# A change to a kernel

A Trainium2 kernel in raw Bass. Each change is traced through the code before it is run; then its result is given, and at the end why.

## The inputs

From the reference program:

~~~python
D_MODEL = 1024
BATCH = 1
SEQ = 512
DEPTH = 2
GLA_HEADS = 4
GLA_DK = 64
GLA_DV = 128
GLA_GATE_RANK = 16
GLA_TAU = 16.0
GLA_CHUNK = 64
MLSTM_HEADS = 4
MLSTM_DH = 128
MLSTM_CONV = 4
MLSTM_CHUNK = 64
SB_HEADS = 8
SB_DH = 64
SB_BLOCK = 128
DIL_PAIRS = ((128, 1), (512, 4), (2048, 16))
DIL_HEADS_PER_GROUP = 4
DIL_DH = 64
DIL_HEADS = len(DIL_PAIRS) * DIL_HEADS_PER_GROUP
N_REL_BUCKETS = 32
REL_MAX_DIST = 2048
D_FF = ((8 * D_MODEL + 3 * 256 - 1) // (3 * 256)) * 256
LN_EPS = 1e-5
RES_ALPHA = (2 * DEPTH) ** 0.25
OUT_BETA = (8 * DEPTH) ** -0.25
ADA_SCALE = 0.1
NEG_INF = -1e30
N_EVEN = (DEPTH + 1) // 2
N_ODD = DEPTH // 2
GLA_QK = GLA_HEADS * GLA_DK
GLA_V = GLA_HEADS * GLA_DV
ML_W = MLSTM_HEADS * MLSTM_DH
AB_SPLITS = (GLA_QK, GLA_QK, GLA_V, GLA_V, GLA_GATE_RANK, 2 * ML_W, ML_W, MLSTM_HEADS, MLSTM_HEADS, ML_W)
AB_IN = sum(AB_SPLITS)
AB_OUT = GLA_V + ML_W
SB_W = SB_HEADS * SB_DH
DIL_W = DIL_HEADS * DIL_DH
CD_IN = sum(CD_SPLITS)
def setup_inputs(seed: int = 0) -> dict:
    key = jax.random.key(seed)
    ks = jax.random.split(key, 22)
    nrm = lambda k, shape, s: jax.random.normal(k, shape, jnp.float32) * s
    d = D_MODEL
    return {
        'x': nrm(ks[0], (BATCH, SEQ, d), 1.0),
        'c': nrm(ks[1], (BATCH, d), 1.0),
        'ada_w': nrm(ks[2], (DEPTH, d, 6 * d), ADA_SCALE * d ** -0.5),
        'ada_b': nrm(ks[3], (DEPTH, 6 * d), 0.01),
        'ln_g': 1.0 + nrm(ks[4], (DEPTH, 2, d), 0.02),
        'ln_b': nrm(ks[5], (DEPTH, 2, d), 0.02),
        'ab_w_in': nrm(ks[6], (N_EVEN, d, AB_IN), d ** -0.5),
        'gla_wa_up': nrm(ks[7], (N_EVEN, GLA_GATE_RANK, GLA_QK), GLA_GATE_RANK ** -0.5),
        'gla_ba': nrm(ks[8], (N_EVEN, GLA_QK), 0.1),
        'gla_norm_g': 1.0 + nrm(ks[9], (N_EVEN, GLA_V), 0.02),
        'ml_conv_w': nrm(ks[10], (N_EVEN, MLSTM_CONV, 2 * ML_W), MLSTM_CONV ** -0.5),
        'ml_conv_b': nrm(ks[11], (N_EVEN, 2 * ML_W), 0.01),
        'ml_b_i': nrm(ks[12], (N_EVEN, MLSTM_HEADS), 0.1),
        'ml_b_f': jnp.linspace(3.0, 6.0, MLSTM_HEADS)[None, :] + nrm(ks[13], (N_EVEN, MLSTM_HEADS), 0.1),
        'ml_norm_g': 1.0 + nrm(ks[14], (N_EVEN, ML_W), 0.02),
        'ab_w_out': nrm(ks[15], (N_EVEN, AB_OUT, d), OUT_BETA * AB_OUT ** -0.5),
        'cd_w_in': nrm(ks[16], (N_ODD, d, CD_IN), d ** -0.5),
        'rel_bias': nrm(ks[17], (N_REL_BUCKETS, DIL_HEADS), 0.5),
        'cd_w_out': nrm(ks[18], (N_ODD, CD_OUT, d), OUT_BETA * CD_OUT ** -0.5),
        'ffn_w1': nrm(ks[19], (DEPTH, d, D_FF), d ** -0.5),
        'ffn_w3': nrm(ks[20], (DEPTH, d, D_FF), d ** -0.5),
        'ffn_w2': nrm(ks[21], (DEPTH, D_FF, d), OUT_BETA * D_FF ** -0.5),
    }
def setup_inputs(seed=0):
    import zlib
    import numpy as np
    out = dict(_drawn_inputs(seed))
    spreads = {}
    factors = {'ada_b': 4.543,
     'gla_wa_up': 3.403,
     'gla_ba': 8.0,
     'gla_norm_g': 141.75,
     'ml_conv_b': 8.0,
     'ml_b_i': 200.0,
     'ml_norm_g': 155.636,
     'rel_bias': 4.95}
    for name, (base, spread) in spreads.items():
        noise = np.random.default_rng([zlib.crc32(name.encode()), seed]).standard_normal(out[name].shape)
        drawn = base * np.exp(spread * noise) if base else spread * noise
        out[name] = jnp.asarray(drawn.astype(out[name].dtype))
    for name, factor in factors.items():
        out[name] = (out[name] * factor).astype(out[name].dtype)
    return out
~~~

## The kernel

This version passes the check below. Parts that the changes do not touch are left out, as marked.

~~~python
from contextlib import ExitStack
import numpy as np
import concourse.bass as bass
from concourse import mybir
ALU = mybir.AluOpType
ACT = mybir.ActivationFunctionType
F32 = mybir.dt.float32
F32R = mybir.dt.float32r
U32 = mybir.dt.uint32
P = 128
D = 1024
S = 512
KC = D // P
TB = S // P
# ... lines 15 to 18 left out
ALPHA = 4 ** 0.25
# ... lines 20 to 22 left out
SLOT = 1024
RAW = 4
RING = 4
# ... lines 26 to 76 left out
SLOTS, N_USED = slot_table()
# ... lines 78 to 94 left out
C_IDENT, C_ONE, C_ZERO, C_KEEP, C_DROP, C_TRI, C_ONES = 0, 128, 129, 130, 258, 386, 514
# ... lines 96 to 114 left out
V_C = 0
V_ADAB = V_C + KC
# ... lines 117 to 128 left out
def build_program(nc, wstream, astream, xT, vecs, const, const0, wa_up, dsel, rel, ln_rows, out):
    ctx = ExitStack()
    sems = {}
    def sem(name):
        if name not in sems:
            sems[name] = ctx.enter_context(nc.semaphore(name))
        return sems[name]
    place = [16512]
    def at(name, shape, dt=F32, offset=None):
        size = int(np.prod(shape[1:])) * 4
        size = (size + 31) // 32 * 32
        if offset is None:
# ... lines 141 to 147 stand in the diff
    raw = at("raw", [P, RAW, SLOT])
    w_hi = at("w_hi", [P, RING, SLOT], F32R)
    w_lo = at("w_lo", [P, RING, SLOT], F32R)
    ada_raw_at = place[0]
    ada_raw = at("ada_raw", [P, 2, SLOT])
    ada_acc = at("ada_acc", [P, SLOT])
# ... lines 154 to 157 left out
    mod = at("mod", [P, 12, KC])
    scl = at("scl", [P, 4, KC])
    bia = at("bia", [P, 4, KC])
    gate1 = at("gate1", [P, 4, KC])
    stats = at("stats", [P, 16, 6])
    mv = at("mv", [P, 16, 2])
    rstd = at("rstd", [P, 16])
    stats2 = at("stats2", [P, 16, 6])
    mv2 = at("mv2", [P, 16, 2])
    cols = at("cols", [P, 6, 16])
    vec_eps = at("vec_eps", [P, 1])
    nmr = at("nmr", [P, TB])
# ... lines 170 to 172 left out
    def ar(name, shape, col, dt=F32):
        assert arena + (col + int(np.prod(shape[1:]))) * 4 <= 229344, (name, arena)
        return at(name, shape, dt, offset=arena + 4 * col)
    hid_hi = ar("hid_hi", [P, FC, S], 0, F32R)
    hid_lo = ar("hid_lo", [P, FC, S], FC * S, F32R)
    gate_mixer = ar("gate_mixer", [P, D], 8192)
    ln_rows2 = ar("ln_rows2", [P, 2, D], 9216)
# ... lines 180 to 186 stand in the diff
    vb = ar("vb", [P, TB, 4, 129], 6144)
    qk = ar("qk", [P, KC, S], 8208)
# ... lines 189 to 224 left out
    ps = ctx.enter_context(nc.psum_tensor("ps", [P, 8, S], F32))
    psf = ps[:].rearrange("p b n -> p (b n)")
    ident = cst[:, C_IDENT:C_IDENT + P]
    one_col = cst[:, C_ONE:C_ONE + 1]
    zero_col = cst[:, C_ZERO:C_ZERO + 1]
    H_BASE = {"in": 0, "cat0": 8, "norm0": 16, "norm1": 32, "cat1": 48, "norm2": 54, "norm3": 0}
# ... lines 231 to 234 left out
    def use(name, free, last_slot=None, own=1):
# ... lines 236 to 250 left out
    def group(name, free0, free1):
        use(name, free0, last(name), own=2)
        use(name + "+", free1, last(name))
# ... lines 254 to 264 left out
    for norm in range(4):
# ... lines 266 to 299 left out
    def tile_of(n, width=P):
        return slice(n * width, (n + 1) * width)
    eps_col = vec_eps[:]
    GLA_BANK = (4, 5, 6, 7)
    O_BANK = (4, 5, 6, 4)
# ... lines 305 to 317 left out
    def v_src(name, tb):
        part, b = (name, tb) if tb < 2 else (name + "+", tb - 2)
        bank = ps[:, pair(part) + b, :]
# ... lines 321 to 330 left out
        h, part = score_step(s)
# ... lines 332 to 340 left out
    def skew_rows(eng):
        eng.dma_start(bass.AP(skew.tensor, 0, [[P * SKEW, 12], [SKEW + 1, P], [1, F_LEN]]),
                      bass.AP(f_dram.tensor, 0, [[F_LEN, 12], [0, P], [1, F_LEN]])).then_inc(sem("skewed"), 16)
    def load_bias(eng):
        for col, g, n in ((0, 1, P), (P, 2, P), (2 * P, 0, 2 * P)):
            eng.dma_start(bt[:, :, col:col + n], skew.rearrange("(h g) q x -> g q h x", g=3)[g][:, :, P - 1:P - 1 + n]
# ... lines 347 to 352 stand in the diff
        return psf[:, 2 * S * tb:2 * S * (tb + 1)]
# ... lines 354 to 360 stand in the diff
        if name not in OUT_K:
            return wstream[STAGES[name][0] + i]
        panel_size = len(panel_slots(OUT_K[name])) * P * SLOT
        start = (STAGES[name + "0"][0] + i // 4) * P * SLOT + i % 4 * 256
        return bass.AP(wstream.tensor, start, [[SLOT, P], [panel_size, 4], [1, 256]])
# ... lines 366 to 372 stand in the diff
        sp.dma_start(vec[:], vecs).then_inc(sem("in_vec"), 16)
        for q in range(4):
# ... lines 375 to 378 left out
            if q == 3:
                sp.dma_start(x_in[:, 0:4, :], xT[0:4 * P].rearrange("(k p) t -> p k t", p=P)).then_inc(sem("in_x0"), 16)
        sp.dma_start(raw[:, 0, :], wstream[0]).then_inc(sem("raw_landed0"), 16)
        sp.dma_start(x_in[:, 4:8, :], xT[4 * P:].rearrange("(k p) t -> p k t", p=P)).then_inc(sem("in_x1"), 16)
# ... lines 383 to 394 left out
        def gate_out(i):
            sp.wait_ge(sem("gate_ready"), i + 1)
            sp.dma_start(bass.AP(row_dram.tensor, (6 + i) * D, [[1, P], [P, KC]]), gate1[:, i, :],
# ... lines 398 to 404 stand in the diff
        def load_ada(i):
# ... lines 406 to 408 left out
        s0 = SLOTS["ffn0"][0]
# ... lines 410 to 467 left out
        for i in range(FC):
# ... lines 469 to 471 left out
            if i == 8:
                sp.wait_ge(sem("slot_done"), d1)
                gate_in(3)
# ... lines 475 to 481 stand in the diff
        def split(s, slot):
# ... lines 483 to 485 left out
        assert RAW == RING
        with pool.Fori(0, N_USED // RING) as i:
# ... lines 488 to 492 left out
    def _(act):
        done = [0]
        def to_hi(s, slot, wait_free=True):
            act.wait_ge(sem(f"raw_landed{slot}"), 16 + 16 * (s // RAW) if isinstance(s, int) else 4 * s + (16 - 4 * slot))
            if wait_free:
                act.wait_ge(sem("slot_done"), s - RING + 1)
            nc.scalar.activation(w_hi[:, slot, :], raw[:, slot, :], ACT.Copy).then_inc(sem("w_hi_ready"), 1)
        def hi_until(n):
            for s in range(done[0], min(n, N_USED)):
                to_hi(s, s % RING, s >= RING)
            done[0] = max(done[0], min(n, N_USED))
        def ahead(name):
            hi_until(SLOTS[name][0] + SLOTS[name][1] + RING - 1)
        def hi_of_chunk(e, n):
            act.wait_ge(sem("h_tmp_ready"), e + 1)
            nc.scalar.activation(h_hi[:, n, :], tmp[:, e % 2, :], ACT.Copy).then_inc(sem("h_hi_ready"), 1)
# ... lines 509 to 512 left out
        for n in range(KC):
            hi_of_chunk(H_BASE["in"] + n, n)
# ... lines 515 to 524 stand in the diff
                wait_full(act, part, 0)
# ... lines 526 to 533 stand in the diff
        nc.scalar.activation(rows[:, 1, :], rows[:, 1, :], ACT.Ln, bias=1.0).then_inc(sem("row_act"), 1)
        ahead("va")
# ... lines 536 to 540 left out
        for p in range(2):
            act.wait_ge(step, p + 1)
            nc.scalar.activation(t1[:, p, :], t1[:, p, :], ACT.Ln, bias=1.0).then_inc(step, 1)
        for p in range(2):
            act.wait_ge(prep, 2 * p + 6)
            nc.scalar.activation(t1[:, p, :], scan_b[:, p, :], ACT.Exp, scale=1 / TAU).then_inc(step, 1)
            nc.scalar.activation(dec[:, p, :], scan_b[:, p, CHUNK - 1::CHUNK], ACT.Exp, scale=1 / TAU)
            nc.scalar.activation(t3[:, p, :], scan_b[:, p, :], ACT.Exp, scale=-1 / TAU).then_inc(step, 1)
        for p in range(2):
            act.wait_ge(prep, p + 9)
            nc.scalar.activation(t2[:, p, :], t2[:, p, :], ACT.Exp, scale=1 / TAU).then_inc(step, 1)
# ... lines 552 to 554 left out
        nc.scalar.activation(em_col, ps[:, 6, 16:32], ACT.Exp, scale=-1.0).then_inc(sem("em_ready"), 1)
        for p in range(4):
            name = f"qkb{p}"
            ahead(name)
            for b in range(2):
# ... lines 560 to 565 left out
                nc.scalar.activation(q_raw[:, ch % CONV_RING, 3:3 + S], ps[:, pair(name) + b, :], ACT.Copy).then_inc(sem("conv_in"), 1)
# ... lines 567 to 570 left out
            if p == 0:
                for k in range(2):
                    act.wait_ge(sem("kd_full"), k + 1)
                    nc.scalar.activation(kdt[:, :, k, :], ps[:, 4 + k, :].rearrange("q (t d) -> q t d", t=TB), ACT.Copy
                                         ).then_inc(sem("kd_ready"), 1)
# ... lines 576 to 581 stand in the diff
                wait_full(act, part, b)
                nc.scalar.activation(og[:, tb, col:col + S], ps[:, pair(part) + b, :], func).then_inc(sem(f"{name}_ready"), 1)
            if name == "ra":
                act.wait_ge(sem("o_done"), TB)
                nc.scalar.activation(cols[:, 5, :], mv[:, :, 1], ACT.Sqrt, bias=eps_col).then_inc(sem("std_gla"), 1)
        def ml_weights(h):
# ... lines 588 to 592 left out
            for j in range(TB):
                bias = a_col[:, j * 4 + h:j * 4 + h + 1]
# ... lines 595 to 614 left out
        nc.scalar.activation(cols[:, 2, :], num[:, :, :, 128].rearrange("q h t -> q (h t)"), ACT.Abs).then_inc(sem("den_abs"), 1)
        act.wait_ge(sem("ml_var"), 1)
        nc.scalar.activation(cols[:, 4, :], cols[:, 4, :], ACT.Sqrt, bias=eps_col).then_inc(sem("ml_std"), 1)
# ... lines 618 to 626 stand in the diff
            def normalize(tb):
# ... lines 628 to 634 stand in the diff
            if following is None:
                normalize(3)
                return
            n0 = SLOTS[following][0]
            hi_until(n0 + 1)
# ... lines 640 to 649 left out
        def ffn(layer):
# ... lines 651 to 653 left out
            def step(j, first=False):
                for s in (4,) if first else (3, 4):
                    to_hi(4 * j + (s0 + s), (s0 + s) % RING)
                for b in range(2):
                    act.wait_ge(*((sem("bank_full"), 2 * j + f0) if b == 0 else (sem("slot_done"), 4 * j + (s0 + 2))))
                    if first:
                        act.wait_ge(sem("h_ready"), H_BASE[f"norm{2 * layer}"] + 2 * KC)
# ... lines 661 to 665 left out
                for b in range(2):
                    act.wait_ge(sem("prod_ready"), 2 * j + (FC * layer + 1 + b))
                    dst = hid_hi[:, b, :] if first else hid_hi[:, bass.ds(2 * j + b, 1), :].rearrange("p o t -> p (o t)")
                    nc.scalar.activation(dst, tmp[:, b, :], ACT.Copy).then_inc(sem("hid_hi_ready"), 1)
# ... lines 670 to 676 left out
        def qk_panel(part):
# ... lines 678 to 686 left out
            nc.scalar.activation(o, src, ACT.Copy, scale=0.125 if name[0] == "q" else 1.0).then_inc(sem("qk1_act"), 1)
        for part in ("qc0", "qc1", "kc0", "kc1"):
# ... lines 689 to 695 left out
        def sb_first(h):
# ... lines 697 to 703 left out
            nc.scalar.activation(a[:], a[:], ACT.Exp, scale=-1.0).then_inc(sem("sb_act"), 1)
            act.wait_ge(sem("sb_act"), 3 * h + 2)
            nc.scalar.activation(a[:], a[:], ACT.Ln, bias=1.0).then_inc(sem("sb_act"), 1)
# ... lines 707 to 712 stand in the diff
                ahead(part)
                v_blocks(part, v_dst[part])
# ... lines 715 to 732 left out
        def dil_exp(h, kind):
            act.wait_ge(sem("nm_ready"), 1)
            for t in range(TB):
                i = nc.scalar.activation(lgs[kind][:, h, t, :], lgs[kind][:, h, t, :], ACT.Exp,
                                         bias=nm[:, kind, TB * t + h:TB * t + h + 1])
# ... lines 738 to 740 left out
        for n in range(0, 16, 2):
# ... lines 742 to 744 left out
            nc.scalar.activation(pt[:, n % 4, :], ps[:, n % 4, :], ACT.Copy).then_inc(sem("turn_act"), 1)
# ... lines 746 to 754 left out
    def _(pe):
# ... lines 756 to 760 left out
            pe.matmul(o, w_h, x_h, start=False, stop=False)
            return pe.matmul(o, w_l, x_h, start=False, stop=stop)
# ... lines 763 to 774 stand in the diff
            first = SLOTS[name][0]
            for s, v in out_free[i]:
                pe.wait_ge(sem(s), v)
            def rows_of(tb, k):
                w = (first + k) % RING
                x_hi, x_lo = x_h[:, k, tile_of(tb)], x_l[:, k, tile_of(tb)]
# ... lines 781 to 795 left out
            for tb in range(TB):
                for k in range(nk - 4, nk):
# ... lines 798 to 800 left out
                    m = rows_of(tb, k)
                    if tb == 3:
# ... lines 803 to 808 stand in the diff
            for hf in range(2):
                part = half_of(hf)
                for q, (name, first) in enumerate(jobs):
                    if hf == 0:
                        wait_pair(pe, name)
                    for u in range(2):
# ... lines 815 to 817 left out
                        for b in range(2):
                            for kk in range(4):
                                k = 4 * u + kk
                                if q == 0 and b == 0:
                                    pe.wait_ge(sem("h_ready"), H_BASE[f"norm{i}"] + KC * hf + k + 1)
# ... lines 823 to 830 left out
        def panel(name, nk, x_h, x_l, ready=None):
            wait_pair(pe, name)
            first = SLOTS[name][0]
            bank = pair(name)
            for i, (k0, n) in enumerate(panel_slots(nk)):
                s = first + i
                slot_waits(s)
                for b in range(2):
                    for kk in range(n):
# ... lines 840 to 842 left out
                        m = mm3(ps[:, bank + b, :], wpart(w_hi, s, kk, b), wpart(w_lo, s, kk, b), x_h[:, k, :], x_l[:, k, :],
                                k == 0, k == nk - 1)
# ... lines 845 to 851 stand in the diff
                s = first + i
                slot_waits(s)
                for tb in range(TB):
                    part, b = (name, tb) if tb < 2 else (name + "+", tb - 2)
                    if i == 0 and tb == 2:
                        wait_pair(pe, part)
                    o = ps[:, pair(part) + b, 0:width]
                    tokens = slice(tb, S, RES) if name == "vd0" else tile_of(tb)
                    for kk in range(kk_n):
                        k = i * kk_n + kk
                        w = slice(kk * width, (kk + 1) * width)
                        start, stop = k == 0, k == KC - 1
                        pe.matmul(o, h_lo[:, k, tokens], w_hi[:, s % RING, w], start=start, stop=False)
                        pe.matmul(o, h_hi[:, k, tokens], w_hi[:, s % RING, w], start=False, stop=False)
                        m = pe.matmul(o, h_hi[:, k, tokens], w_lo[:, s % RING, w], start=False, stop=stop)
# ... lines 867 to 891 stand in the diff
            m = mm3(ps[0:96, 0, :], w_hi[:, 0, k * P:k * P + 96], w_lo[:, 0, k * P:k * P + 96], h_hi[:, k, :], h_lo[:, k, :],
# ... lines 893 to 895 left out
        pe.sem_inc(sem("slot_done"), 1)
# ... lines 897 to 903 stand in the diff
        ada_cols(2)
        panel("qa", KC, h_hi, h_lo)
        panel("ka", KC, h_hi, h_lo)
# ... lines 907 to 918 left out
        for h in range(4):
# ... lines 920 to 924 left out
            if h == 3:
                pe.wait_ge(sem("mod_ready"), 3)
# ... lines 927 to 931 left out
        def chunk_sums(p):
            for c in range(NCH - 1):
                if c == 0:
                    pe.wait_ge(*((sem("gla_p_ready"), 4) if p == 0 else (sem("st_ready"), 7)))
# ... lines 936 to 942 left out
        chunk_sums(0)
# ... lines 944 to 951 stand in the diff
                pe.wait_ge(sem("o_done"), 1)
            bank = O_BANK[tb]
            for h in range(4):
                pe.matmul(ps[:, bank, tile_of(h)], gla_p[:, h, tile_of(tb)], va[:, tb, tile_of(h)],
                          start=h == 0, stop=False, skip_group_check=True)
            for h in (0, 2, 1, 3):
# ... lines 958 to 961 left out
                for c in (2 * tb, 2 * tb + 1):
                    if c:
                        r = 64 * (c % 2)
# ... lines 965 to 971 stand in the diff
            pe.matmul(ps[:, NG_BANK[h % 2], :], mcon[0:4, M_SEL + h * P:M_SEL + (h + 1) * P], neg_g[:],
# ... lines 973 to 993 left out
            m.then_inc(sem("num_full"), 1)
# ... lines 995 to 1001 stand in the diff
        ml_scores(1)
# ... lines 1003 to 1010 left out
        def turn_in(e, n, src, ready):
            pe.wait_ge(*ready)
            if n >= 2:
                pe.wait_ge(sem("h_tmp_ready"), e - 1)
            for tb in range(TB):
                m = pe.transpose(ps[:, 4 + n % 2, tile_of(tb)], src(tb), ident)
            m.then_inc(sem("cat_full"), 1)
        pe.wait_ge(sem("num_ready"), 4)
        for n in range(KC):
# ... lines 1020 to 1026 stand in the diff
            i = where[f"gate{layer}_0"]
            def step(j):
                for m_ in range(2):
                    bank = pair(f"gate{layer}_0") if m_ == 0 else pair(f"up{layer}_0")
# ... lines 1031 to 1045 left out
            if layer == 0:
# ... lines 1047 to 1050 left out
                pe.wait_ge(sem("mod_ready"), 10)
# ... lines 1052 to 1065 left out
        pe.wait_ge(sem("mod_ready"), 11)
# ... lines 1067 to 1092 left out
        def sb_av(h):
            c, r = h // 2, 64 * (h % 2)
            pe.wait_ge(sem("att_ready"), h + 1)
            if h == 0:
                pe.wait_ge(sem("mod_ready"), 12)
            if h == 2:
                pe.wait_ge(sem("staged"), 1)
            if h == 4:
                pe.wait_ge(sem("h_tmp_ready"), H_BASE["cat1"] + 2)
# ... lines 1102 to 1106 left out
        for i, part in enumerate(FILL):
# ... lines 1108 to 1158 left out
        def pv_round(n):
# ... lines 1160 to 1162 left out
            if part == 0 and h >= 2:
                pe.wait_ge(*((sem("dil_out"), 1) if h == 2 else (sem("h_tmp_ready"), H_BASE["cat1"] + 5)))
# ... lines 1165 to 1171 left out
        pe.wait_ge(sem("h_tmp_ready"), H_BASE["cat1"] + 4)
# ... lines 1173 to 1179 left out
        pe.wait_ge(sem("h_tmp_ready"), H_BASE["cat1"] + 6)
# ... lines 1181 to 1183 left out
    def _(dve):
        chain = [0]
        V = nc.vector
        def link(ins):
            chain[0] += 1
            ins.then_inc(sem("dve_chain"), 1)
            dve.wait_ge(sem("dve_chain"), chain[0])
        def vcol(c, n=1):
            return vec[:, c:c + n]
        def lo_of_chunk(e, n):
            dve.wait_ge(sem("h_hi_ready"), e + 1)
            V.tensor_tensor(h_lo[:, n, :], tmp[:, e % 2, :], h_hi[:, n, :].bitcast(F32), ALU.subtract).then_inc(sem("h_ready"), 1)
        def tmp_free(e):
            if e >= 2:
                dve.wait_ge(sem("h_ready"), e - 1)
        def ada_slot(i, src, first):
            k = i % KC
            if first:
                if i:
                    dve.wait_ge(sem("ada_step"), i)
                V.tensor_scalar(ada_acc[:], src, c_act[:, k:k + 1], None, ALU.mult).then_inc(sem("ada_step"), 1)
            else:
# ... lines 1206 to 1214 stand in the diff
            for k in ks:
                i = KC * blk + k
                dve.wait_ge(sem(f"ada_landed{i % 2}"), 16 * ((i - 16) // 2 + 1))
                ada_slot(i, ada_raw[:, i % 2, :], k == 0)
        def gate_col(i):
            dve.wait_ge(sem("mod_ready"), (3, 6, 9, 12)[i])
            V.tensor_scalar(gate1[:, i, :], mod[:, (2, 5, 8, 11)[i], :], 1.0, None, ALU.add).then_inc(sem("gate_ready"), 1)
        def derive(i, blk_shift, blk_scale, ln):
            if ln is None:
                V.tensor_scalar(scl[:, i, :], mod[:, blk_scale, :], 1.0, None, ALU.add)
                link(V.tensor_copy(bia[:, i, :], mod[:, blk_shift, :]))
                return
            V.scalar_tensor_tensor(scl[:, i, :], mod[:, blk_scale, :], 1.0, vcol(V_LNG + ln * KC, KC), ALU.add, ALU.mult)
            link(V.scalar_tensor_tensor(bia[:, i, :], mod[:, blk_scale, :], 1.0, vcol(V_LNB + ln * KC, KC), ALU.add, ALU.mult))
            link(V.tensor_tensor(bia[:, i, :], bia[:, i, :], mod[:, blk_shift, :], ALU.add))
        dve.wait_ge(sem("c_ready"), 1)
        for blk in range(2):
# ... lines 1232 to 1238 left out
        dve.wait_ge(sem("mod_ready"), 2)
# ... lines 1240 to 1242 left out
        def chunk_from(e, n, src, i):
            tmp_free(e)
            V.tensor_scalar(tmp[:, e % 2, :], src, scl[:, i, n:n + 1], bia[:, i, n:n + 1], ALU.mult, ALU.add
                            ).then_inc(sem("h_tmp_ready"), 1)
        for n in range(KC):
            if n == 4:
                dve.wait_ge(sem("in_x1"), 16)
            chunk_from(n, n, x_in[:, n, :], 0)
# ... lines 1251 to 1257 stand in the diff
        V.tensor_scalar(rows[:, 1, :], fps, vec[64:68, V_BF:V_BF + 1], 0.0, ALU.add, ALU.max)
        V.tensor_scalar(rows[:, 2, :], fps, vec[64:68, V_BF:V_BF + 1], 0.0, ALU.add, ALU.min).then_inc(sem("row_step"), 1)
# ... lines 1260 to 1278 left out
        for p in range(2):
            V.tensor_scalar(t1[:, p, :], ps[:, 4 + p, :], vcol(V_BA + p), 0.0, ALU.add, ALU.max)
            V.tensor_scalar(t2[:, p, :], ps[:, 4 + p, :], vcol(V_BA + p), 0.0, ALU.add, ALU.min).then_inc(prep, 1)
# ... lines 1282 to 1284 left out
        for p in range(2):
# ... lines 1286 to 1288 left out
            V.tensor_tensor_scan(scan_b[:, p, :], mcon[:, M_RESET:M_RESET + S], t2[:, p, :], 0.0, ALU.mult, ALU.add).then_inc(prep, 1)
# ... lines 1290 to 1294 left out
        for p in range(2):
            dve.wait_ge(sem("prep_act"), 2 * p + 5)
            wait_full(dve, "qa", p)
            V.scalar_tensor_tensor(q_in[:, p, :], ps[:, pair("qa") + p, :], 0.125, t1[:, p, :], ALU.mult, ALU.mult).then_inc(prep, 1)
        for p in range(2):
            dve.wait_ge(sem("prep_act"), 2 * p + 6)
            wait_full(dve, "ka", p)
            V.tensor_tensor(k_in[:, p, :], ps[:, pair("ka") + p, :], t3[:, p, :], ALU.mult).then_inc(prep, 1)
            dve.wait_ge(sem("prep_act"), p + 9)
            V.tensor_tensor(tmp[:, p, :], ps[:, pair("ka") + p, :], t2[:, p, :], ALU.mult).then_inc(prep, 1)
# ... lines 1305 to 1310 left out
        def conv(p):
            for b in range(2):
# ... lines 1313 to 1323 left out
                V.scalar_tensor_tensor(y, q_raw[:, ch % CONV_RING, 0:S], tap(0), y, ALU.mult, ALU.add).then_inc(sem("conv_done"), 1)
# ... lines 1325 to 1332 left out
        def states(p):
            for c in range(NCH - 1):
                dve.wait_ge(sem("kv_full"), 2 * p + (1 if c < 4 else 2))
                if c:
                    dve.wait_ge(sem("st_ready"), 7 * p + c)
# ... lines 1338 to 1344 left out
                i.then_inc(sem("st_ready"), 1)
# ... lines 1346 to 1353 left out
        for tb in range(TB):
# ... lines 1355 to 1363 left out
            for h in range(4):
                i = V.scalar_tensor_tensor(og[:, tb, tile_of(h)], ps[:, O_BANK[tb], tile_of(h)], mv[:, 4 * tb + h, 0:1],
                                           og[:, tb, tile_of(h)], ALU.subtract, ALU.mult)
            i.then_inc(sem("o_done"), 1)
        dve.wait_ge(sem("std_gla"), 1)
        link(V.reciprocal(rstd[:], cols[:, 5, :]))
        dve.wait_ge(sem("o_done"), TB)
# ... lines 1371 to 1377 stand in the diff
            dve.wait_ge(sem("ng_full"), h + 1)
            if h == 0:
# ... lines 1380 to 1419 left out
        link(V.tensor_tensor(cols[:, 3, :].rearrange("q (h t) -> q h t", h=4), cols[:, 2, :].rearrange("q (h t) -> q h t", h=4),
                             em_col.rearrange("q (t h) -> q h t", h=4), ALU.max))
        link(V.reciprocal(cols[:, 3, :], cols[:, 3, :]))
# ... lines 1423 to 1429 stand in the diff
            o = og[:, :, S + h * P:S + (h + 1) * P]
            V.tensor_tensor(o, o, rstd[:, 4 * h:4 * h + 4].unsqueeze(2).to_broadcast([P, TB, P]), ALU.mult
                            ).then_inc(sem("og_ready"), 1)
        for n in range(KC):
            e = H_BASE["cat0"] + n
            dve.wait_ge(sem("cat_full"), n + 1)
            tmp_free(e)
            V.tensor_scalar(tmp[:, e % 2, :], ps[:, 4 + n % 2, :], vcol(V_GN + n), None, ALU.mult).then_inc(sem("h_tmp_ready"), 1)
# ... lines 1438 to 1443 stand in the diff
            if n % 2 == 0:
                dve.wait_ge(sem("xt_full"), KC * i + 4 * hf + n // 2 + 1)
            V.tensor_scalar(tmp_half(e), turned_bank(hf, n), scl[:, i + 1, n:n + 1], bia[:, i + 1, n:n + 1], ALU.mult, ALU.add
                            ).then_inc(sem("h_tmp_ready"), 1)
        def lo_of_half(i, hf, n):
            e = H_BASE[f"norm{i}"] + KC * hf + n
            dve.wait_ge(sem("h_hi_ready"), e + 1)
            V.tensor_tensor(h_lo[:, n, half_of(hf)], tmp_half(e), h_hi[:, n, half_of(hf)].bitcast(F32), ALU.subtract
                            ).then_inc(sem("h_ready"), 1)
        def half_chunks(i, hf):
            for n in range(KC):
                tmp_of_half(i, hf, n)
                if n >= 2:
# ... lines 1457 to 1477 stand in the diff
                link(V.reciprocal(rstd[:, tb:tb + 1], cols[:, 5, tb:tb + 1]))
                V.scalar_tensor_tensor(nmr[:, tb:tb + 1], mv[:, tb, 0:1], -1.0, rstd[:, tb:tb + 1], ALU.mult, ALU.mult
# ... lines 1480 to 1489 stand in the diff
            if i < 3:
# ... lines 1491 to 1501 left out
            V.memset(cols[:, 2, 0:1], 0.0).then_inc(sem("x_next"), 1)
        def ffn(layer):
# ... lines 1504 to 1506 left out
            def step(j, first=False):
                for b in range(2):
                    dve.wait_ge(*((sem("bank_full"), 2 * j + f0) if b == 0 else (sem("slot_done"), 4 * j + (s0 + 4))))
                    dve.wait_ge(sem("silu_ready"), 2 * j + (FC * layer + 1 + b))
                    V.tensor_tensor(tmp[:, b, :], tmp[:, b, :], ps[:, up + b, :], ALU.mult).then_inc(sem("prod_ready"), 1)
# ... lines 1512 to 1520 left out
            with dve.Fori(0, FC // 4) as it:
# ... lines 1522 to 1532 left out
                dve.wait_ge(sem("ada_cols"), it + 6)
                V.tensor_tensor(mod[:, bass.ds(it + 5, 1), :].rearrange("p o t -> p (o t)"), ps[:, 7, 0:KC],
                                vec[:, bass.ds(KC * it + (V_ADAB + 5 * KC), KC)], ALU.add).then_inc(sem("mod_ready"), 1)
# ... lines 1536 to 1541 left out
        def qk_panel(part):
# ... lines 1543 to 1548 left out
            V.tensor_scalar(o, src, 0.125 if name[0] == "q" else 1.0, None, ALU.mult).then_inc(sem("qk1_dve"), 1)
# ... lines 1550 to 1580 left out
        def sb_chunk(n):
# ... lines 1582 to 1585 left out
            V.tensor_copy(tmp[:, e % 2, :], src).then_inc(sem("h_tmp_ready"), 1)
            lo_of_chunk(e, n)
        softplus(0)
        for i, part in enumerate(FILL):
# ... lines 1590 to 1595 left out
            else:
                if i == 3:
                    dve.wait_ge(sem("av_done"), 2)
                    V.tensor_copy(ada_acc[:, 0:S], ps[:, AV_BANK[0], :]).then_inc(sem("staged"), 1)
# ... lines 1600 to 1628 left out
        V.tensor_scalar(nm, ps[:, 4, 0:32].rearrange("q (a b) -> q a b", a=2), -1.0, None, ALU.mult).then_inc(sem("nm_ready"), 1)
        def dil_out(h):
# ... lines 1631 to 1635 left out
            if h:
                dve.wait_ge(*((sem("dil_out"), h // 2 + 1) if h % 2 else (sem("h_tmp_ready"), H_BASE["cat1"] + 5)))
            link(V.reciprocal(rec[r:r + 64, :], ps[64 - r:P - r, 6 + h % 2, :]))
            V.tensor_tensor(tmp[r:r + 64, e % 2, :], ps[r:r + 64, 6 + h % 2, :], rec[r:r + 64, :], ALU.mult
                            ).then_inc(sem("h_tmp_ready" if h % 2 else "dil_out"), 1)
# ... lines 1641 to 1655 left out
def weight_stream(w):
# ... lines 1657 to 1663 left out
    def group(name, a, kk, width):
        first, count = STAGES[name]
        for i in range(count):
            s[first + i] = tiles(a[i * kk * P:(i + 1) * kk * P], kk, width)
# ... lines 1668 to 1743 left out
~~~

## The check

Each version is built for the chip and then run in the instruction-level simulator with its race detector on. The run must end, and the outputs must be finite and agree with the reference within bounds. A version can fail by a data race, a semaphore race, a deadlock, NaN or inf, wrong values, a read of memory that it has not written, or a refusal by the build. The simulator fills memory that was never written with NaN and refuses most reads of bytes that still belong to an earlier tile.

## Change 1, to the kernel above

~~~diff
--- before.py
+++ after.py
@@ -141,7 +141,8 @@
             offset = place[0]
             place[0] += size
         return nc.alloc_sbuf_tensor_at(name, shape, dt, offset=offset)
-    xa = at("xa", [P, TB, D])
+    xa = at("xa", [P, KC, TB, P])
+    x_in = xa[:].rearrange("q n t c -> q n (t c)")
     hi_at = place[0]
     h_hi = at("h_hi", [P, KC, S], F32R)
     h_lo = at("h_lo", [P, KC, S], F32R)
@@ -180,7 +181,6 @@
     gate_ffn = at("gate_ffn", [P, KC, S], offset=hi_at)
     row_dram = nc.dram_tensor("row_scratch", (10, D), F32, kind="Internal").ap()
     ada_first = ar("ada_first", [P, 16, SLOT], 0)
-    x_in = ar("x_in", [P, KC, S], 16384)
     rows_gb = at("rows_gb", [P, 2, D], offset=hi_at + KC * S * 4)
     og = ar("og", [P, TB, D], 0)
     va = ar("va", [P, TB, S], 4096)
@@ -347,6 +347,10 @@
                           ).then_inc(sem("bt_loaded"), 16)
     def tmp_half(e):
         return tmp[:, e % 2, half_of(e // 2 % 2)]
+    def x_rows(tb):
+        return xa[:, :, tb, :]
+    def by_chunk(ap):
+        return ap.rearrange("q (n c) -> q n c", c=P)
     def half_of(hf):
         return slice(256 * hf, 256 * hf + 256)
     def y_bank(tb):
@@ -354,7 +358,8 @@
     def turned_bank(hf, n):
         return ps[:, 4 * hf + n // 2, 256 * (n % 2):256 * (n % 2) + 256]
     def gate_row(i):
-        return gate_mixer[:].rearrange("q (a x) -> q a x", a=4) if i % 2 == 0 else gate_ffn[:, 0:4, 256:512]
+        g = gate_mixer[:].rearrange("q (a x) -> q a x", a=4) if i % 2 == 0 else gate_ffn[:, 0:4, 256:512]
+        return g.rearrange("q a (b c) -> q a b c", c=P)
     def slot_source(s):
         name = next(n for n in SLOTS if SLOTS[n][0] <= s < SLOTS[n][0] + SLOTS[n][1])
         i = s - SLOTS[name][0]
@@ -366,7 +371,7 @@
     def store_of(name):
         return STAGES[name][0] - SLOTS[name][0]
     block = ctx.enter_context(nc.Block())
-    ADA_AFTER = {5: 2, 23: 3, 28: 4}
+    ADA_AFTER = {5: 2, 23: 3, 35: 4}
     ROWS_AFTER = 14
     @block.sync
     def _(sp):
@@ -398,7 +403,7 @@
                          allow_slow_non_contiguous=True).then_inc(sem(f"gate_stored{i}"), 16)
         def gate_in(i):
             sp.wait_ge(sem(f"gate_stored{i}"), 16)
-            sp.dma_start(gate_row(i), bass.AP(row_dram.tensor, (6 + i) * D, [[0, P], [256, 4], [1, 256]])).then_inc(sem("gate_landed"), 16)
+            sp.dma_start(gate_row(i).rearrange("q a b c -> q a (b c)"), bass.AP(row_dram.tensor, (6 + i) * D, [[0, P], [256, 4], [1, 256]])).then_inc(sem("gate_landed"), 16)
         def ln_in(i):
             sp.wait_ge(sem("ln_stored"), 32)
             sp.dma_start(ln_rows2[:], bass.AP(row_dram.tensor, i * D, [[0, P], [3 * D, 2], [1, D]])).then_inc(sem("ln_landed"), 16)
@@ -475,7 +480,7 @@
                 sp.dma_start(rows_gb[:], ln_rows).then_inc(sem("in_rows"), 16)
         for tb in range(TB):
             sp.wait_ge(sem("out_ready"), tb + 1)
-            sp.dma_start(out[tile_of(tb), :], xa[:, tb, :]).then_inc(sem("stored"), 16)
+            sp.dma_start(by_chunk(out[tile_of(tb), :]), x_rows(tb)).then_inc(sem("stored"), 16)
         sp.wait_ge(sem("stored"), 16 * TB)
     @block.gpsimd
     def _(pool):
@@ -515,10 +520,9 @@
             if n % 2:
                 hi_until(n // 2 + 1)
         hi_until(RING)
-        for part in range(2):
-            act.wait_ge(sem("x_turned"), part + 1)
-            for tb in range(TB):
-                nc.scalar.activation(xa[:, tb, part * S:(part + 1) * S], ps[:, 4 * part + tb, :], ACT.Copy).then_inc(sem("xa_ready"), 1)
+        def x_chunk(n):
+            act.wait_ge(sem("x_turned"), n + 1)
+            nc.scalar.activation(xa[:, n, :, :].rearrange("q t c -> q (t c)"), ps[:, 7, :], ACT.Copy).then_inc(sem("xa_ready"), 1)
         def v_blocks(name, dst):
             for tb in (0, 2):
                 part = name if tb == 0 else name + "+"
@@ -526,8 +530,8 @@
                 nc.scalar.activation(dst(tb), v_src(name, tb), ACT.Copy).then_inc(sem("v_act"), 1)
         ahead("narrow")
         wait_full(act, "narrow", 0)
-        act.wait_ge(sem("xa_ready"), KC)
         nc.scalar.activation(a_low[:], ps[0:16, pair("narrow"), :], ACT.Copy).then_inc(sem("low_ready"), 1)
+        nc.scalar.preload_act_table_set("natural_log_exp_and_others")
         act.wait_ge(sem("row_step"), 2)
         nc.scalar.activation(rows[:, 1, :], rows[:, 1, :], ACT.Exp).then_inc(sem("row_act"), 1)
         act.wait_ge(sem("row_act"), 1)
@@ -576,6 +580,9 @@
         ahead("vb")
         v_blocks("vb", v_dst["vb"])
         for name, func, col in (("ra", ACT.Silu, 0), ("ob", ACT.Sigmoid, S)):
+            for i in range(4):
+                hi_until(SLOTS[name][0] + i + RING)
+                x_chunk((0 if name == "ra" else 4) + i)
             ahead(name)
             for tb in range(TB):
                 part, b = (name, tb) if tb < 2 else (name + "+", tb - 2)
@@ -618,9 +625,12 @@
         for n in range(KC):
             hi_of_chunk(H_BASE["cat0"] + n, n)
         def hi_of_half(i, hf, n):
-            e = H_BASE[f"norm{i}"] + KC * hf + n
-            act.wait_ge(sem("h_tmp_ready"), e + 1)
-            nc.scalar.activation(h_hi[:, n, half_of(hf)], tmp_half(e), ACT.Copy).then_inc(sem("h_hi_ready"), 1)
+            if n == 0:
+                act.wait_ge(sem("derived"), i + 1)
+            if n % 2 == 0:
+                act.wait_ge(sem("xt_full"), KC * i + 4 * hf + n // 2 + 1)
+            nc.scalar.activation(h_hi[:, n, half_of(hf)], turned_bank(hf, n), ACT.Identity, scale=scl[:, i + 1, n:n + 1],
+                                 bias=bia[:, i + 1, n:n + 1]).then_inc(sem("h_hi_ready"), 1)
         def norm(i, name, following):
             hi_until(SLOTS[name][0] + SLOTS[name][1])
             warm_sqrt()
@@ -628,7 +638,7 @@
                 act.wait_ge(sem("mv_ready"), TB * i + tb + 1)
                 nc.scalar.activation(cols[:, 5, tb:tb + 1], mv[:, tb, 1:2], ACT.Sqrt, bias=eps_col).then_inc(sem("std_ready"), 1)
                 act.wait_ge(sem("nmr_ready"), TB * i + tb + 1)
-                nc.scalar.activation(xa[:, tb, :], xa[:, tb, :], ACT.Identity, scale=rstd[:, tb:tb + 1], bias=nmr[:, tb:tb + 1]
+                nc.scalar.activation(x_rows(tb), x_rows(tb), ACT.Identity, scale=rstd[:, tb:tb + 1], bias=nmr[:, tb:tb + 1]
                                      ).then_inc(sem("xh_ready"), 1)
             for tb in range(3):
                 normalize(tb)
@@ -707,6 +717,7 @@
         def sb_second(h):
             act.wait_ge(sem("tri_full"), h + 1)
             nc.scalar.activation(sb_a[h % 2][:], psf[:, sb_col(h):sb_col(h) + SC], ACT.Exp).then_inc(sem("att_exp"), 1)
+        nc.scalar.preload_act_table_set("natural_log_exp_and_others")
         sb_first(0)
         for i, part in enumerate(FILL):
             if part[0] == "v":
@@ -763,12 +774,14 @@
         def wpart(w, s, kk, b):
             return w[:, s % RING, kk * 256 + b * P:kk * 256 + (b + 1) * P]
         def turn(i, hf):
+            if i == 0 and hf == 0:
+                pe.wait_ge(sem("mod_ready"), 5)
             pe.wait_ge(sem("r_ready"), TB * i + 2 * hf + 2)
             for n in range(KC):
                 for tb in (2 * hf, 2 * hf + 1):
                     if n == 0:
                         pe.wait_ge(sem("xh_ready"), TB * i + tb + 1)
-                    m = pe.transpose(turned_bank(hf, n)[:, tile_of(tb % 2)], xa[:, tb, tile_of(n)], ident)
+                    m = pe.transpose(turned_bank(hf, n)[:, tile_of(tb % 2)], xa[:, n, tb, :], ident)
                 if n % 2:
                     m.then_inc(sem("xt_full"), 1)
         def out_rows(i, name, nk, x_h, x_l, ready, first_wait=None):
@@ -803,6 +816,9 @@
                         m.then_inc(sem("slot_done"), 1)
                 if tb < 3:
                     m.then_inc(sem("y_full"), 1)
+                if i == 0 and tb == 1:
+                    pe.wait_ge(sem("r_ready"), 1)
+                    ada_cols(4, 1)
                 if tb == 2 and i < 3:
                     turn(i, 0)
         def halves(i, jobs):
@@ -845,7 +861,7 @@
                         if b == 0 and k == nk - 1:
                             m.then_inc(sem("bank_full"), 1)
                 m.then_inc(sem("slot_done"), 1)
-        def group(name, kk_n, width):
+        def group(name, kk_n, width, beside=None):
             first, count = SLOTS[name]
             wait_pair(pe, name)
             for i in range(count):
@@ -867,25 +883,25 @@
                     if i == count - 1 and tb < TB - 1:
                         m.then_inc(sem("bank_full"), 1)
                 m.then_inc(sem("slot_done"), 1)
-        def ada_cols(blk):
+                if beside is not None:
+                    turn_x(beside + i)
+        def ada_cols(blk, bank=7):
             pe.wait_ge(sem("ada_step"), KC * (blk + 1) if isinstance(blk, int) else KC * blk + KC)
             for n in range(KC):
-                m = pe.matmul(ps[:, 7, n:n + 1], ada_acc[:, tile_of(n)], one_col, start=True, stop=True)
+                m = pe.matmul(ps[:, bank, n:n + 1], ada_acc[:, tile_of(n)], one_col, start=True, stop=True)
             m.then_inc(sem("ada_cols"), 1)
-        def turn_x(part):
-            pe.wait_ge(sem(f"in_x{part}"), 16)
+        def turn_x(n):
+            if n == 0:
+                pe.wait_ge(sem("st_ready"), 14)
+            else:
+                pe.wait_ge(sem("xa_ready"), n)
             for tb in range(TB):
-                for n in range(4):
-                    m = pe.transpose(ps[:, 4 * part + tb, tile_of(n)], x_in[:, 4 * part + n, tile_of(tb)], ident)
+                m = pe.transpose(ps[:, 7, tile_of(tb)], x_in[:, n, tile_of(tb)], ident)
             m.then_inc(sem("x_turned"), 1)
         pe.wait_ge(sem("in_const"), 16)
         ada_cols(0)
-        turn_x(0)
         pe.wait_ge(sem("mod_ready"), 1)
         ada_cols(1)
-        pe.wait_ge(sem("mod_ready"), 2)
-        turn_x(1)
-        pe.wait_ge(sem("xa_ready"), 4)
         slot_waits(0)
         for k in range(KC):
             pe.wait_ge(sem("h_ready"), H_BASE["in"] + k + 1)
@@ -897,7 +913,6 @@
         group("va", 2, S)
         pe.wait_ge(sem("in_mcon"), 32)
         pe.wait_ge(sem("low_ready"), 1)
-        pe.wait_ge(sem("xa_ready"), 8)
         for p in range(2):
             m = pe.matmul(ps[:, 4 + p, :], mcon[0:16, M_WAUP + p * P:M_WAUP + (p + 1) * P], a_low[:], start=True, stop=True)
         m.then_inc(sem("gate_full"), 1)
@@ -944,8 +959,7 @@
         panel("qkb3", KC, h_hi, h_lo)
         chunk_sums(1)
         group("vb", 2, S)
-        group("ra", 2, S)
-        ada_cols(3)
+        group("ra", 2, S, beside=0)
         pe.wait_ge(sem("st_ready"), 14)
         for tb in range(TB):
             if tb == 3:
@@ -965,7 +979,9 @@
                         m = pe.matmul(ps[r:r + 64, bank, tile_of(h)], q_in[64 * e:64 * e + 64, p, c * CHUNK:(c + 1) * CHUNK],
                                       st[64 * e:64 * e + 64, p, c - 1, :], start=False, stop=True, skip_group_check=True)
             m.then_inc(sem("o_full"), 1)
-        group("ob", 2, S)
+        group("ob", 2, S, beside=4)
+        pe.wait_ge(sem("xa_ready"), KC)
+        ada_cols(3)
         def neg_rows(h):
             if h >= 2:
                 pe.wait_ge(sem("ml_w_ready"), h - 1)
@@ -995,7 +1011,6 @@
         wait_free(pe, "ob")
         wait_free(pe, "ob+")
         pe.wait_ge(sem("o_done"), TB)
-        ada_cols(4)
         neg_rows(0)
         ml_scores(0)
         neg_rows(1)
@@ -1020,7 +1035,7 @@
             turn_in(H_BASE["cat0"] + n, n, lambda tb: og[:, tb, tile_of(n)], (sem("og_ready"), 1 if n < 4 else n - 2))
         pe.wait_ge(sem("ml_w_ready"), 4)
         pe.wait_ge(sem("ml_a_ready"), 4)
-        pe.wait_ge(sem("mod_ready"), 5)
+        pe.wait_ge(sem("mod_ready"), 4)
         out_rows(0, "out0", KC, h_hi, h_lo, ("h_ready", H_BASE["cat0"]), ("h_tmp_ready", H_BASE["cat0"] + KC))
         def ffn(layer):
             s0 = SLOTS[f"ffn{layer}"][0]
@@ -1206,9 +1221,9 @@
                 dve.wait_ge(sem("ada_step"), i)
                 V.scalar_tensor_tensor(ada_acc[:], src, c_act[:, k:k + 1], ada_acc[:], ALU.mult, ALU.add
                                        ).then_inc(sem("ada_step"), 1)
-        def mod_block(blk):
+        def mod_block(blk, bank=7):
             dve.wait_ge(sem("ada_cols"), blk + 1)
-            V.tensor_tensor(mod[:, blk, :], ps[:, 7, 0:KC], vcol(V_ADAB + blk * KC, KC), ALU.add).then_inc(sem("mod_ready"), 1)
+            V.tensor_tensor(mod[:, blk, :], ps[:, bank, 0:KC], vcol(V_ADAB + blk * KC, KC), ALU.add).then_inc(sem("mod_ready"), 1)
         def ada_block(blk, before=True, ks=range(KC)):
             if blk > 2 and before:
                 mod_block(blk - 1)
@@ -1251,7 +1266,6 @@
             if n >= 1:
                 lo_of_chunk(n - 1, n - 1)
         lo_of_chunk(KC - 1, KC - 1)
-        dve.wait_ge(sem("xa_ready"), KC)
         V.memset(vb[:, :, :, 128:129], 1.0)
         wait_full(dve, "narrow", 0)
         fps, ips = ps[64:68, 0, :], ps[32:36, 0, :]
@@ -1371,7 +1385,7 @@
         V.tensor_tensor(og[:, :, 0:S].rearrange("q t (h d) -> q t h d", h=4), og[:, :, 0:S].rearrange("q t (h d) -> q t h d", h=4),
                         rstd[:].rearrange("q (t h) -> q t h", t=TB).unsqueeze(3).to_broadcast([P, TB, 4, P]),
                         ALU.mult).then_inc(sem("og_ready"), 1)
-        ada_block(4)
+        mod_block(3)
         dve.wait_ge(sem("o_full"), TB)
         V.memset(cols[:, 2, 0:1], 0.0).then_inc(sem("pv_free"), 1)
         def masked(h):
@@ -1423,7 +1437,6 @@
         link(V.tensor_tensor(cols[:, 4, :], mv2[:, :, 1], cols[:, 3, :], ALU.mult))
         V.tensor_tensor(cols[:, 4, :], cols[:, 4, :], cols[:, 3, :], ALU.mult).then_inc(sem("ml_var"), 1)
         dve.wait_ge(sem("ml_std"), 1)
-        mod_block(4)
         link(V.reciprocal(rstd[:], cols[:, 4, :]))
         link(V.tensor_tensor(rstd[:], rstd[:], cols[:, 3, :], ALU.mult))
         for h in range(4):
@@ -1438,6 +1451,7 @@
             if n >= 1:
                 lo_of_chunk(e - 1, n - 1)
         lo_of_chunk(H_BASE["cat0"] + KC - 1, KC - 1)
+        ada_block(4, False)
         def tmp_of_half(i, hf, n):
             e = H_BASE[f"norm{i}"] + KC * hf + n
             dve.wait_ge(sem("h_ready"), max(H_BASE[f"norm{i}"], e - 3))
@@ -1457,21 +1471,24 @@
                     lo_of_half(i, hf, n - 2)
             for n in (KC - 2, KC - 1):
                 lo_of_half(i, hf, n)
+        def modulation(i):
+            dve.wait_ge(sem("mod_ready"), (5, 8, 11)[i])
+            derive(i + 1, (3, 6, 9)[i], (4, 7, 10)[i], i)
+            V.memset(cols[:, 2, 0:1], 0.0).then_inc(sem("derived"), 1)
         def norm(i, name):
-            if i < 3:
-                dve.wait_ge(sem("mod_ready"), (5, 8, 11)[i])
-                derive(i + 1, (3, 6, 9)[i], (4, 7, 10)[i], i)
+            if i in (1, 2):
+                modulation(i)
             end = SLOTS[name][0] + SLOTS[name][1]
             dve.wait_ge(sem("gate_landed"), 16 * (i + 1))
             def residual(tb):
                 dve.wait_ge(*((sem("y_full"), 3 * i + tb + 1) if tb < 3 else (sem("slot_done"), end)))
-                y = y_bank(tb)
-                link(V.tensor_tensor(y.rearrange("q (a x) -> q a x", a=4), y.rearrange("q (a x) -> q a x", a=4), gate_row(i), ALU.mult))
-                ins = V.scalar_tensor_tensor(xa[:, tb, :], xa[:, tb, :], ALPHA, y, ALU.mult, ALU.add)
+                y = y_bank(tb).rearrange("q (a b c) -> q a b c", a=4, c=P)
+                link(V.tensor_tensor(y, y, gate_row(i), ALU.mult))
+                ins = V.scalar_tensor_tensor(x_rows(tb), x_rows(tb), ALPHA, by_chunk(y_bank(tb)), ALU.mult, ALU.add)
                 ins.then_inc(sem("r_ready"), 1)
                 dve.wait_ge(sem("r_ready"), TB * i + tb + 1)
                 for b in range(2):
-                    ins = V.bn_stats(stats[:, 2 * tb + b, :], xa[:, tb, b * S:(b + 1) * S])
+                    ins = V.bn_stats(stats[:, 2 * tb + b, :], xa[:, 4 * b:4 * b + 4, tb, :])
                 link(ins)
                 V.bn_aggr(mv[:, tb, :], stats[:, 2 * tb:2 * tb + 2, :].rearrange("p a b -> p (a b)")).then_inc(sem("mv_ready"), 1)
                 dve.wait_ge(sem("std_ready"), TB * i + tb + 1)
@@ -1480,10 +1497,13 @@
                                        ).then_inc(sem("nmr_ready"), 1)
             def affine(tb, rows2, done):
                 dve.wait_ge(sem("xh_ready"), TB * i + tb + 1)
-                link(V.tensor_tensor(xa[:, tb, :], xa[:, tb, :], rows2[:, 0, :], ALU.mult))
-                V.tensor_tensor(xa[:, tb, :], xa[:, tb, :], rows2[:, 1, :], ALU.add).then_inc(done, 1)
+                link(V.tensor_tensor(x_rows(tb), x_rows(tb), by_chunk(rows2[:, 0, :]), ALU.mult))
+                V.tensor_tensor(x_rows(tb), x_rows(tb), by_chunk(rows2[:, 1, :]), ALU.add).then_inc(done, 1)
             for tb in range(3):
                 residual(tb)
+                if i == 0 and tb == 0:
+                    mod_block(4, 1)
+                    modulation(0)
                 if i == 3 and tb:
                     dve.wait_ge(sem("in_rows"), 16)
                     affine(tb - 1, rows_gb, sem("out_ready"))
~~~

### Trace

1. The hunks, in order.
   - `xa` becomes `[P, KC, TB, P]`. `x_in` becomes a view of it, and the arena `x_in` is removed.
   - `x_rows`, `by_chunk` and the 4-D `gate_row` are added; `gate_in` and the output store are reshaped.
   - `ADA_AFTER` moves block 4 from 28 to 35.
   - ACT: the early `xa` copies become `x_chunk(n)` from bank 7 inside "ra"/"ob". Two table preloads are added. `hi_of_half` reads `turned_bank` with `scl`/`bia`.
   - PE: `turn` waits `mod_ready` 5 and reads `xa[:, n, tb, :]`. `ada_cols(4, 1)` goes into `out_rows`, and `group` gains `beside`. `turn_x` becomes per chunk, `ada_cols(3)` moves after "ob", and several early waits go.
   - DVE: `mod_block` takes a bank, block 4 moves after cat0, `modulation`/`derived` are added, and norm operands are reshaped.

2. In-place view. `x_in[:, n, t*128+c]` is `xa[:, n, t, c]`. `turn_x(n)` transposes `x_in[:, n, tile_of(tb)]` (features of chunk n by tokens of tb) into bank 7, columns `tile_of(tb)`. `x_chunk(n)` writes the 512 columns back to `xa[:, n, :, :]`. The result is tokens by features at `[n, tb]`, as `x_rows` expects. Does a write destroy unread input? `x_chunk(n)` waits `x_turned` n+1, and chunk n is read by that turn only. DVE's earlier `chunk_from` reads precede the `h_ready` values that PE consumed. The total SBUF demand does not grow.

3. Turn handshake, "ra". First trip: slot 0 of the group finishes, `turn_x(0)` waits `st_ready` 14, and ACT waits `x_turned` 1 and gives `xa_ready` 1. Middle trip: `turn_x(2)` waits `xa_ready` 2, so bank 7 is free. Last in "ob": `turn_x(7)` waits `xa_ready` 7. Can ACT starve PE of weights? Before `x_chunk(i)`, ACT runs `hi_until(first+i+4)`. Slot first+i+3 needs `slot_done >= first+i`, which is met when the group's slot i-1 is done. PE needs only slot first+i for that trip, so there is no cycle. "ra" `bank_full` consumers come after the four trips on ACT, and PE does not need them inside "ra".

4. Between the groups, ACT evacuates "ra", then waits `o_done` 4. PE issues the O matmuls into banks 4, 5, 6, 4, and DVE gives `o_done` after `ra_ready`. PE then enters "ob", whose first three slots `ahead("ra")` already split. ACT resumes with `hi_until` for "ob". `ada_cols(3)` waits `xa_ready` 8, so bank 7 has been read. DVE's `mod_block(3)` comes after `std_gla`, which ACT issues before the "ob" trips. No cycle.

5. Earlier and later owners of bank 7. `GLA_BANK[3]` is 7, and `chunk_sums(0)` waits `gla_p_ready` 4 before the states; `st_ready` 14 follows. After "ob", the old code left block 4 in bank 7 from before `neg_rows(0)` until after `ml_std`, so the mLSTM part did not write bank 7 in that span. `out_rows(0)` now waits `mod_ready` 4, which orders bank 7's read before y bank 6/7 writes. `pair`'s table is left out.

6. Removed early waits. `mod_ready` 2 on PE guarded bank 7. The next writer, `ada_cols(2)`, waits `ada_step` 24, which DVE reaches after its own block 1 read. PE's `xa_ready` waits guarded banks 0 to 7 against turns that no longer occur. On bank 0, ACT reads partitions 0 to 15 while DVE reads 32 to 35 and 64 to 67; these are different quadrants. DVE's `vb` memset overlaps `ada_first`, whose readers are earlier DVE instructions, known complete through DVE's wait for `ada_cols` 2, which PE gives after `ada_step` 16.

7. Block 4. Could SP's loads at 35 stop it? Counting slots from the widths gives narrow 0, va 1-4, qa/ka 5-8, qkb 9-16, vb 17-20, ra 21-24, ob 25-28, out0 29-36. If the loads precede slot 36, they wait for DVE's `ada_block(4, False)`. That follows cat0 and needs only `turn_in` and `hi_of_chunk`, both before `out_rows` on their engines. Slot 36 then arrives. The SP loop itself is left out.
   `ada_acc` reuse: `mod_block(3)` has waited `ada_cols` 4, so PE's reads are finished. DVE's next block is also after `mod_block(4, 1)`.

8. `ada_cols(4, 1)` writes bank 1, half of `y_bank(0)` (banks 0 and 1). It follows `r_ready` 1, which the last reader of y 0 raises. `start=True` clears bits in bank 1 only, where no group is open; tb 1 used banks 2 and 3. Is there a cycle? DVE's residual(0) needs `y_full` 1, `gate_landed`, `std_ready` and its own steps, all available after tb 0. DVE then waits `ada_cols` 5, which PE reaches after tb 1. `turn(0, 0)` waits `mod_ready` 5 before overwriting banks 0 to 3. The count is consistent: DVE raises the fifth `mod_ready` there.

9. `derived`. `modulation(i)` runs once each for i = 0, 1, 2, raising 1, 2, 3, and ACT waits i+1. `derive` links the `bia` writes before the memset, and `scl` is written earlier on the same queue. ACT's Identity with pointer scale and bias is legal, and its single rounding differs from DVE's tiny; `h_lo` subtracts the actual `h_hi`.

10. Does the new early `h_hi` write hit live data? In norm 0, `xt_full` for half 0 comes after tb 2 on PE. Tb 3 reads columns 384:512, while half 0 writes 0:256. Half 1 is turned after all four `r_ready`, so `gate_ffn[:, 0:4, 256:512]`, which aliases `h_hi`, has been read.

11. ACT and DVE now both wait the same `xt_full` value and read `turned_bank(hf, n)`, same quadrants, unordered. Both are reads, so no value depends on order inside a memory model. The Trainium skill's PSUM page, however, counts ScalarE-read with VectorE-read on one bank and quadrant as a collision on the chip. Whether the detector reports read against read is not shown. This is an open risk for B.

12. Does PE overwrite a turned bank before ACT's read? `halves` waits `h_ready` chunk by chunk at job 0, then job 1 follows all eight. Each `h_ready` comes from `lo_of_half`, which waits ACT's `h_hi_ready`. Job 0's own banks rest on `wait_pair`, whose conditions are left out. If the condition is all eight `h_tmp_ready`, tmp 7 follows lo 5, so banks 0 to 2 are read by ACT; bank 3 would not be proved. A second possible B, not decided by printed lines.

13. Operand shapes. The gate multiply has three free dims `[4, 2, 128]`, the rank that the passing `og` multiply uses for `tensor_tensor`. `x_rows` and `by_chunk` both give `[P, 8, 128]`. The DMA merge of `(b c)` is contiguous. `bn_stats` takes `[P, 4, 128]`, 512 elements in all; the Trainium skill does not say what rank it accepts. The table preloads only select a set; Copy appears in every set.

14. Weighing. Semaphore counts, bank 7 and bank 1 all close. The riskiest new access is ACT's read of `turned_bank`; it is ordered after PE by the `xt_full` wait and, for most later writes, before PE by `h_hi_ready` through `h_ready`. The residue is the read-read overlap, job 0's hidden wait and the `bn_stats` operand. The forecast is a pass, with a data race as the main alternative.

Verdict before the run: it passes the check (chance of passing: 68 in 100).

### Result

The version failed with a data race.

~~~text
PsumBankConflict: PSUM bank conflict (core 0): Activation READ(ps) and the earlier DVE READ(ps) both use PSUM bank 0, partitions 0-31, and nothing orders them: the earlier instruction is DVE instruction #325 and engine Activation is only synchronized with DVE instructions through #323.
Prior Instruction I-7438 : DVE TensorScalarPtr wait:S[h_ready]>=16 out=[dt.float32@tmp_57_set+512:[[1024, 128], [1, 256]]] in=[dt.float32@ps_set+256:[[4096, 128], [1, 256]], dt.float32@scl_62_set+9:[[32, 128], [1, 1]], dt.float32@bia_63_set+9:[[32, 128], [1, 1]]] op0=AluOpType.mult reverse0=False op1=AluOpType.add reverse1=False apply_transpose=False is_tensor_scalar_addr=False is_scalar_tensor_tensor=False is_tensor_tensor_scan=False negate_second_output=False  update:S[h_tmp_ready]++1
Current Instruction I-966 : ACT Activation wait:S[xt_full]>=1 out=[dt.float32r@h_hi_50_set:[[4096, 128], [1, 256]]] in=[dt.float32@ps_set:[[4096, 128], [1, 256]], dt.float32@bia_63_set+8:[[32, 128], [1, 1]], dt.float32@scl_62_set+8:[[32, 128], [1, 1]], 0] func=ActivationFunctionType.Identity  update:S[h_hi_ready]++1
~~~

## Trying a fix

Step 11 found it. The current ACT instruction I-966 reads `turned_bank(0, 0)` with `scl_62_set+8`; prior DVE I-7438, #325, reads `turned_bank(0, 1)` with `+9`, both in bank 0. ACT must wait for DVE's second read; PE needs ACT's reads too, as step 12 warned.

~~~diff
--- before.py
+++ after.py
@@ -630,4 +630,5 @@
             if n % 2 == 0:
                 act.wait_ge(sem("xt_full"), KC * i + 4 * hf + n // 2 + 1)
+                act.wait_ge(sem("h_tmp_ready"), H_BASE[f"norm{i}"] + KC * hf + n + 2)
             nc.scalar.activation(h_hi[:, n, half_of(hf)], turned_bank(hf, n), ACT.Identity, scale=scl[:, i + 1, n:n + 1],
                                  bias=bia[:, i + 1, n:n + 1]).then_inc(sem("h_hi_ready"), 1)
@@ -828,4 +829,5 @@
                     if hf == 0:
                         wait_pair(pe, name)
+                        pe.wait_ge(sem("h_ready"), H_BASE[f"norm{i}"] + KC)
                     for u in range(2):
                         s = first + u
~~~

ACT now enters each bank after both DVE reads, while DVE moves to another bank. DVE issues `lo_of_half` n only after `tmp_of_half` n+1, so the larger count closes no cycle. The PE wait covers ACT's reads of all four first-half banks, and those chunks need only turns already issued. Left-out lines of the halves and a second hidden fault are the remaining risks; a pass is likelier. Chance of passing: 77 in 100.

The patched version passed the check.

The pass confirms that ordering ACT's read after both DVE reads of a bank removes the conflict; it was not run on a chip. ACT still reads `turned_bank` directly but gives up its overlap with DVE on one bank. "PE needs ACT's reads too" rests on left-out `wait_pair` conditions: no run tested that wait alone, and it gives up job 0's chunk-by-chunk start in the first half, perhaps more order than needed.

## Why change 1 failed

The deciding rule agrees with the Trainium skill's PSUM page: two engines in one bank and 32-partition quadrant conflict, two reads included, disjoint columns included. Before the change only DVE read the turned banks; ACT copied `tmp_half(e)` after `h_tmp_ready` e+1.

A run on a chip can go wrong. The page reports `PSUM_COLLISION`, status 1004 and wrong data for colliding ScalarE and VectorE reads when they overlap in time.

The trace in hindsight. Step 11 found the pair and cited the page's rule, yet set against it "Both are reads, so no value depends on order inside a memory model" and left the matter open. That argument does not carry to PSUM: on the page that step 11 cites, colliding reads return wrong data. The check's own text names a data race but not a PSUM bank conflict; that the check counts this conflict as a data race is shown by the result. The unordered pair followed from the printed lines and the hazard from the page, so step 14 should have weighed a failure above a pass.

Step 12 also miscounted. `half_chunks` issues `lo_of_half(n - 2)` after `tmp_of_half(n)`, so tmp 7 follows lo 4, not lo 5. That covers ACT's reads of banks 0 and 1 and half of bank 2, not banks 0 to 2. Its possible second race, job 0 overwriting a bank that ACT still reads, was never shown by a run. The patched version rules it out for the first half with PE's wait for eight `h_ready` counts.

To carry over. When a change lets one engine access a PSUM bank and quadrant that another engine also accesses, look for a wait, or a chain of waits, that orders the two accesses; disjoint columns, and both being reads, do not excuse its absence.
